# A change to a kernel

A Trainium2 kernel in Tile for eight cores. Each change is traced through the code before it is run; then its result is given, and at the end why.

## The inputs

From the reference program:

~~~python
D_MODEL = 1024
BATCH = 1
SEQ = 512
DEPTH = 2
CTX_LEN = 256
GRID_W = 64
N_MOD = 9
ATTN_WIDTH = 512
CONV_WIDTH = 256
FOURIER_WIDTH = 256
MIX_WIDTH = ATTN_WIDTH + CONV_WIDTH + FOURIER_WIDTH
N_HEADS = 4
HEAD_DIM = 64
V_DIM = 2 * HEAD_DIM
QK_WIDTH = N_HEADS * 2 * HEAD_DIM
V_WIDTH = N_HEADS * V_DIM
ATTN_IN = 2 * QK_WIDTH + V_WIDTH
CONV_IN = 2 * CONV_WIDTH
IN_WIDTH = ATTN_IN + CONV_IN + FOURIER_WIDTH
CONV_K = 31
FOURIER_GROUPS = 4
FOURIER_GDIM = FOURIER_WIDTH // FOURIER_GROUPS
D_FF = 2816
ROPE_BASE = 10000.0
ROT_AXIS = HEAD_DIM // 2
Q_BLOCK = 128
EPS = 1e-6
kernel_name = "hybrid_diffattn_conformer_fnet_macaron_dit"
~~~

The reference program's inputs, by name, type and shape, before any split over the cores:

~~~text
x: bfloat16 [1, 512, 1024]
c: bfloat16 [1, 1024]
ctx: bfloat16 [1, 256, 1024]
c_ctx: bfloat16 [1024]
w_ada: bfloat16 [2, 1024, 9216]
b_ada: bfloat16 [2, 9216]
g_ffn1: bfloat16 [2, 1024]
g_mix: bfloat16 [2, 1024]
g_ffn2: bfloat16 [2, 1024]
w_ffn1_gate: bfloat16 [2, 1024, 2816]
w_ffn1_up: bfloat16 [2, 1024, 2816]
w_ffn1_down: bfloat16 [2, 2816, 1024]
w_ffn2_gate: bfloat16 [2, 1024, 2816]
w_ffn2_up: bfloat16 [2, 1024, 2816]
w_ffn2_down: bfloat16 [2, 2816, 1024]
w_in: bfloat16 [2, 1024, 2304]
lambda_q1: bfloat16 [2, 64]
lambda_k1: bfloat16 [2, 64]
lambda_q2: bfloat16 [2, 64]
lambda_k2: bfloat16 [2, 64]
g_subln: bfloat16 [2, 128]
w_dw: bfloat16 [2, 31, 256]
b_dw: bfloat16 [2, 256]
g_conv_ln: bfloat16 [2, 256]
b_conv_ln: bfloat16 [2, 256]
w_pw: bfloat16 [2, 256, 256]
b_pw: bfloat16 [2, 256]
w_fourier: bfloat16 [2, 256, 256]
b_fourier: bfloat16 [2, 256]
w_out: bfloat16 [2, 1024, 1024]
g_final: bfloat16 [1024]
~~~

## The kernel

This version passes the check below. Parts that the changes do not touch are left out, as marked.

~~~python
import math
import ml_dtypes
import numpy as np
import concourse.bass as bass
from concourse import mybir
BF = mybir.dt.bfloat16
F32 = mybir.dt.float32
F16 = mybir.dt.float16
F32R = mybir.dt.float32r
ACT = mybir.ActivationFunctionType
OP = mybir.AluOpType
AX = mybir.AxisListType
FFT = 2
GROUPS = [list(range(8))]
EPS = 1e-6
CORES = ("core_a", "core_b", "hbm")
I32 = mybir.dt.int32
RC0 = 0.703952253
RC1 = 2.38924456
RC2 = 3.0 / (RC0 * RC0)
RK2 = (0.5 * RC0 ** 3) ** -2
ORDERED = {mybir.EngineType.PE, mybir.EngineType.Pool, mybir.EngineType.Activation, mybir.EngineType.DVE}
NTOK = {"L": 64, "C": 32}
def input_shard_spec():
    return {
        "c": (None, CORES),
        "c_ctx": (CORES,),
        "w_ada": (None, CORES, None),
        "w_ffn1_gate": (None, None, CORES),
        "w_ffn1_up": (None, None, CORES),
        "w_ffn1_down": (None, CORES, None),
        "w_ffn2_gate": (None, None, CORES),
        "w_ffn2_up": (None, None, CORES),
        "w_ffn2_down": (None, CORES, None),
    }
def _bf(a):
    return np.ascontiguousarray(a.astype(np.float32).astype(ml_dtypes.bfloat16))
def _fp(a):
    return np.ascontiguousarray(a.astype(np.float32))
def _hf(a):
    return np.ascontiguousarray(a.astype(np.float16))
def _tables():
# ... lines 43 to 63 left out
    t["ident16"] = _hf(np.eye(128))
    for nm, size in (("L", 512), ("C", 256)):
        k = np.outer(np.arange(size), np.arange(size)) % size
        a = 2 * np.pi * k / size
        both = np.stack([np.cos(a), np.sin(a)], 1) / math.sqrt(size)
        t["dft" + nm] = _hf(both.reshape(size // 128, 128, 2, size).transpose(1, 0, 2, 3))
    dt = np.zeros((128, 4, 64))
    for r in range(4):
# ... lines 72 to 79 left out
def kernel(tc, ins, outs):
    from contextlib import ExitStack
    with ExitStack() as es:
        _Kernel(tc, ins, outs, es).run()
def run(steps):
    for _ in steps:
        pass
def step(steps):
    for x in steps:
        if x != "op":
            return
def both(a, b):
    live = [a, b]
    while live:
        for g in list(live):
            if next(g, None) != "op":
                live.remove(g)
class _Kernel:
    def __init__(self, tc, ins, outs, es):
        self.tc, self.nc, self.ins, self.out = tc, tc.nc, ins, outs[0]
        self.const = es.enter_context(tc.sbuf_pool(name="const", bufs=1))
        self.wp = es.enter_context(tc.sbuf_pool(name="wp", bufs=1))
        self.ap = es.enter_context(tc.sbuf_pool(name="ap", bufs=1))
        self.pp = es.enter_context(tc.psum_pool(name="pp", bufs=2))
        self.gate = None
        self.hid, self.rcv, self.cm = {}, {}, {}
    def st(self, pool, shape, dt, name, bufs=1, tag=None):
        return pool.tile(shape, dt, name=name, tag=tag or name, bufs=bufs)
    def ps(self, tag="mm", shape=(128, 512), dt=F32):
        return self.pp.tile(list(shape), dt, name=tag, tag=tag, bufs=2 if tag == "mm" else 1)
    def ld(self, out, in_):
        d = self.nc.sync.dma_start(out=out, in_=in_)
        if self.gate is not None:
            self.tc.add_manual_dep(
                d.ins, self.gate.ins.name, mybir.DependencyInfo(mybir.DependencyClass.Sync, mybir.DependencyReason.DATA), reason="load window")
    def gated(self, inst, loads):
        if loads:
            self.gate = inst
            loads()
            self.gate = None
    def ps2(self, shape=(128, 2, 512)):
        return self.pp.tile(list(shape), F32, name="gu", tag="gu", bufs=2)
    def allgather(self, out, in_, name):
        with self.tc.collective(replica_groups=GROUPS, shared_outs=[out], sems=1, stream=name) as cc:
            (r,) = cc.sems
            inc = cc.remote_dma_broadcast_einops(out, in_, remote_sem=r, repeat="R p f -> S p R f")
            cc.wait_inc(r, inc, acquire=[out])
    def alltoall(self, out, in_, name):
        with self.tc.collective(replica_groups=GROUPS, shared_outs=[out], sems=1, stream=name) as cc:
            (r,) = cc.sems
            inc = cc.remote_dma_broadcast_einops(out, in_, remote_sem=r, rearrange="R p S f -> S p R f")
            cc.wait_inc(r, inc, acquire=[out])
    def setup(self):
        nc, ins = self.nc, self.ins
# ... lines 134 to 138 left out
        def table(name, pool=self.const, eng=None):
            a = tab[name]
            t = self.st(pool, list(a.shape), {"float32": F32, "float16": F16}.get(str(a.dtype), BF), "t_" + name)
            src = nc.inline_tensor(a, name="tab_" + name)
            if eng is None:
                self.ld(out=t[:], in_=src[:])
            else:
                eng.dma_start(out=t[:], in_=src[:])
            self.cst[name] = t
# ... lines 148 to 161 left out
        for a in range(2):
            nc.vector.memset(rows[a][:], 0.0)
            pos = 0
            for nm, l in lay[a]:
                src = ins[nm][:] if l is None else ins[nm][l]
                if len(src.shape) == 2:
                    nl = src.shape[1] // 128
                    src = src.rearrange("l (c p) -> (l c) p", p=128)
                    self.vcol[nm, 0], self.vcol[nm, 1] = (a, pos), (a, pos + nl)
                else:
                    src = src.rearrange("(c p) -> c p", p=128)
                    self.vcol[nm, l] = (a, pos)
                n = src.shape[0]
                vloads.append((rows[a][pos:pos + n, :], src))
# ... lines 176 to 182 left out
        xv = ins["x"][0].rearrange("(t p) f -> p t f", p=128)
        cv = ins["ctx"][0].rearrange("(t p) f -> p t f", p=128)
        for t in range(3):
            nc.sync.dma_start(out=xt[:, t], in_=xv[:, t])
# ... lines 187 to 191 left out
        def later():
            self.load_dw(0)
            self.load_ffn(0, 1, "ud")
            self.ld(out=c0[:], in_=cv[:, 0])
            self.ld(out=c1[:], in_=cv[:, 1])
            for st, nm in (("L", "x"), ("C", "ctx")):
                n = NTOK[st]
                t = self.st(self.wp, [n, 1024], BF, "own" + st, tag="wk" if st == "L" else "wq")
                self.ld(out=t[:], in_=ins[nm][0, bass.ds(self.pid * n, n), :])
                own[st] = t
            for o, src in vloads[4:]:
# ... lines 203 to 230 left out
        def vec(a):
            v = self.st(self.const, [128, 128], F32, f"vec{a}")
            p = self.ps("cv", [128, 128], BF)
            nc.tensor.transpose(p[:], rows[a][:], self.cst["ident"][:])
            nc.vector.tensor_copy(v[:], p[:])
            self.vec.append(v)
# ... lines 237 to 239 left out
        self.first_transpose("L", 1)
        self.do_mods(0, 0, later)
        self.first_rstd("L")
        self.cast_ffn()
# ... lines 244 to 252 left out
        def rest():
            vec(1)
            self.lam_setup()
            for st in ("L", "C"):
                n = NTOK[st]
                r = self.st(self.const, [128, 8, n], F32, "res" + st)
                p = self.ps("mm", [128, 8, n], BF)
                for k in range(8):
                    nc.tensor.transpose(p[:, k, :], own[st][:, k * 128:(k + 1) * 128], self.cst["ident"][0:n, 0:n])
                nc.vector.tensor_copy(r[:], p[:])
                self.res[st] = r
        self.rest = rest
    def v(self, nm, l, o=0, n=1):
        a, c = self.vcol[nm, l]
        return self.vec[a][:, c + o:c + o + n]
    def hT32(self, st, k):
        b = (1, 3, 5, 7, 10, 12, 14, 16)[k]
        return self.hT[st][:, b:b + 2].rearrange("p b k t -> p (b k t)").bitcast(F32R)
    def load_ada(self, l, i):
        t = self.st(self.wp, [128, 3072], BF, "wada")
        self.ld(out=t[:], in_=self.ins["w_ada"][l, :, i * 3072:(i + 1) * 3072])
        self.wada = getattr(self, "wada", {})
        self.wada[l, i] = t
    def load_ffn(self, l, i, what="gud"):
        ins = self.ins
# ... lines 278 to 292 left out
        nc, ins = self.nc, self.ins
        w = {}
        win = ins["w_in"][l]
        def cols(name, lo, n, dst):
            self.ld(out=dst, in_=win[:, lo].rearrange("(k p) n -> p k n", p=128))
# ... lines 298 to 322 left out
    def load_out(self, l):
        w = self.wmix[l]
        w["out"] = self.st(self.wp, [128, 8, 1024], BF, "wout")
        for k in range(0, 8, 2):
            self.ld(out=w["out"][:, k:k + 2], in_=self.ins["w_out"][l, k * 128:(k + 2) * 128].rearrange("(k p) n -> p k n", p=128))
    def lam_load(self):
        self.lamv = self.st(self.ap, [128, 4, 2, 64], BF, "lamv", tag="rcv2L")
        for i, nm in enumerate(("lambda_q1", "lambda_k1", "lambda_q2", "lambda_k2")):
            self.ld(out=self.lamv[:, i], in_=self.ins[nm][:, :].partition_broadcast(128))
    def lam_setup(self):
        nc, t = self.nc, self.lamv
# ... lines 334 to 353 left out
        nc.vector.tensor_scalar(out=self.leps[:], in0=self.leps[:], scalar1=EPS * RK2, scalar2=None, op0=OP.mult)
    def do_mods(self, l, i, loads=None):
        nc = self.nc
        w = self.wada[l, i]
        p = self.ps("cv")
        for c in range(24):
            nc.tensor.matmul(p[:, 4 * c:4 * c + 4], lhsT=w[:, c * 128:(c + 1) * 128], rhs=self.sc[:].rearrange("p a b -> p (a b)"), start=True, stop=True)
        part = self.st(self.ap, [128, 48], F32, "modpart")
        pv = p[:, 0:96].rearrange("p (c h j) -> p c h j", h=2, j=2)
        nc.vector.tensor_copy(part[:].rearrange("p (c j) -> p c j", j=2), pv[:, :, 0, :])
        last = nc.vector.tensor_tensor(out=part[:].rearrange("p (c j) -> p c j", j=2), in0=part[:].rearrange("p (c j) -> p c j", j=2), in1=pv[:, :, 1, :], op=OP.add)
        self.gated(last, loads)
        allp = self.st(self.ap, [128, 8, 48], F32, "modall", tag="fft", bufs=FFT)
        self.allgather(allp[:], part[:], "M")
        self.allp = allp
    def end_mods(self, l, i):
        nc, allp = self.nc, self.allp
        m = self.st(self.const, [128, 3, 8, 2], F32, f"mod{l}{i}")
        mf = m[:].rearrange("p a b c -> p (a b c)")
        nc.vector.tensor_reduce(out=mf, in_=allp[:].rearrange("p r c -> p c r"), axis=AX.X, op=OP.add)
        b = self.v("b_ada", l, i * 24, 24)
        m2 = m[:].rearrange("p a b c -> p (a b) c")
        for j in range(2):
            nc.vector.tensor_tensor(out=m2[:, :, j], in0=m2[:, :, j], in1=b, op=OP.add)
        g = self.v(("g_ffn1", "g_mix", "g_ffn2")[i], l, 0, 8)
        for j in range(2):
            nc.vector.scalar_tensor_tensor(out=m[:, 1, :, j], in0=m[:, 1, :, j], scalar=1.0, in1=g, op0=OP.add, op1=OP.mult)
        if i != 1:
            nc.vector.tensor_scalar(out=m[:, 2], in0=m[:, 2], scalar1=0.25, scalar2=None, op0=OP.mult)
        self.mods[l, i] = m
    def rstd(self, p, n, scale, name, eps=EPS, bufs=1, v=None):
        g = self.rstd_ops(p, n, scale, name, eps, bufs, v)
        while True:
            try:
                next(g)
            except StopIteration as e:
                return e.value
# ... lines 391 to 410 left out
    def squares(self, st, lo, hi):
        n, res = NTOK[st], self.res[st]
        if lo == 0:
            self.sq[st] = self.st(self.ap, [128, 8, n], F32R, "sq" + st)
        self.nc.scalar.activation(out=self.sq[st][:, lo:hi], in_=res[:, lo:hi], func=ACT.Square)
    def norm_rstd(self, st):
        nc, n = self.nc, NTOK[st]
        p = self.ps("nm")
        g = 256 // n
        for k in range(0, 8, g):
            nc.tensor.matmul(p[:, 0:256], lhsT=self.ones[:], rhs=self.sq[st][:, k:k + g], start=k == 0, stop=k + g == 8)
        s = self.st(self.ap, [128, n], F32, "rs_n" + st)
        nc.vector.tensor_reduce(out=s[:], in_=p[:, 0:256].rearrange("p (k t) -> p t k", t=n), axis=AX.X, op=OP.add)
        return self.rstd(s[:], n, 1.0 / 1024, "n" + st, v=s)
    def norm_gather(self, st, l, i, between=None, joint=None):
# ... lines 426 to 438 left out
        with self.tc.collective(replica_groups=GROUPS, shared_outs=outs + more, sems=len(outs + more), stream=st + "2") as cc:
# ... lines 440 to 442 left out
            def send(x):
                x = x.rearrange("p k t -> p (k t)")
                q = len(incs)
                incs.append(cc.remote_dma_broadcast_einops(outs[q], x, remote_sem=cc.sems[q], repeat="R p f -> S p R f"))
# ... lines 447 to 458 left out
            for q, inc in enumerate(incs):
                cc.wait_inc(cc.sems[q], inc, acquire=[outs[q]])
    def busy(self, k):
        p = self.ps("nm")
        for _ in range(k):
            self.nc.tensor.matmul(p[:], lhsT=self.diag[:, 0, 0, :], rhs=self.diag[:, 0, 0:4, :], start=True, stop=True)
    def first_squares(self, st):
        nc, xin = self.nc, self.xin[st]
        nt = len(xin)
        ss = self.st(self.const, [128, nt], F32, "ss" + st)
        for t in range(nt):
            junk = self.st(self.ap, [128, 1024], BF, "junk", tag="fft", bufs=FFT)
            if t % 2 == 0 and st == "L":
                nc.vector.scalar_tensor_tensor(out=junk[:], in0=xin[t], scalar=1.0, in1=xin[t], op0=OP.mult, op1=OP.mult, accum_out=ss[:, t:t + 1])
            else:
                nc.scalar.activation(out=junk[:], in_=xin[t], func=ACT.Square, accum_out=ss[:, t:t + 1])
        self.fs = getattr(self, "fs", {})
        self.fs[st] = [ss, None, {}, {}]
    def first_rstd(self, st):
        nc, nt = self.nc, len(self.xin[st])
        N = nt * 128
        r = self.rstd(self.fs[st][0][:], nt, 1.0 / 1024, "f" + st)
        pb = self.ps("nm")
        for t in range(nt):
            nc.tensor.matmul(pb[:, t * 128:(t + 1) * 128], lhsT=r[:, t:t + 1].to_broadcast([128, 128]), rhs=self.ident32[:], start=True, stop=True)
        rb = self.st(self.ap, [128, N], F32, "rb" + st, tag="xa" + st)
        nc.vector.tensor_copy(rb[:], pb[:, 0:N])
        self.fs[st][1] = rb
    def first_transpose(self, st, i):
        nc, xin = self.nc, self.xin[st]
        nt = len(xin)
        per = 8 // nt
        p = self.ps("mm", [128, per, nt * 128], BF)
        for k in range(per):
            for t in range(nt):
                nc.tensor.transpose(p[:, k, t * 128:(t + 1) * 128], xin[t][:, (i * per + k) * 128:(i * per + k + 1) * 128], self.cst["ident"][:])
        self.fs[st][2][i] = p
    def first_scale(self, st, i):
        nt = len(self.xin[st])
        N, per = nt * 128, 8 // nt
        g = i + (0 if st == "L" else 4)
        t = self.st(self.ap, [128, per, N], F32, f"xn{st}", tag="snd" if g % 2 else "rcv", bufs=3)
        self.nc.vector.tensor_tensor(
            out=t[:], in0=self.fs[st][2][i][:], in1=self.fs[st][1][:].unsqueeze(1).to_broadcast([128, per, N]), op=OP.mult)
        self.fs[st][3][i] = t
    def first_mod(self, st, i):
        nc = self.nc
        per = 8 // len(self.xin[st])
        m, j = self.mods[0, 0], 0 if st == "L" else 1
        for kk in range(per):
            k = i * per + kk
            x = self.fs[st][3][i][:, kk]
            if k % 2 == 0 or st == "C":
                nc.scalar.activation(out=self.hT32(st, k), in_=x, func=ACT.Identity, bias=m[:, 0, k, j:j + 1], scale=m[:, 1, k, j:j + 1])
            else:
                nc.vector.tensor_scalar(out=self.hT32(st, k), in0=x, scalar1=m[:, 1, k, j:j + 1], scalar2=m[:, 0, k, j:j + 1], op0=OP.mult, op1=OP.add)
# ... lines 515 to 527 left out
        def cast_down():
            nc.scalar.copy(out=da[:, 0], in_=d[:, 0])
            nc.vector.tensor_copy(da[:, 1], d[:, 1])
            nc.scalar.copy(out=db[0:96], in_=d[0:96, 2])
        self.cast_down = cast_down
        self.w32 = ([g32[:, k] for k in range(8)], [ua[:, k] for k in range(4)] + [ub[:, k] for k in range(4)], [da[:, 0], da[:, 1], db])
    def rhs(self, st, k):
        return self.hT[st][:, 1:9, k, :]
    def up(self, st, l, i, m, loads=None, mid=None):
        nc, n = self.nc, NTOK[st]
        N = 8 * n
# ... lines 539 to 558 left out
        def act():
            t = self.st(self.ap, [128, N], F32, "fft" + st, tag="fft", bufs=FFT)
            nc.scalar.activation(out=t[0:mw], in_=p[0:mw, 0, 0:N], func=ACT.Tanh, scale=0.5)
            nc.vector.scalar_tensor_tensor(out=t[0:mw], in0=t[0:mw], scalar=1.0, in1=p[0:mw, 0, 0:N], op0=OP.add, op1=OP.mult)
            nc.vector.scalar_tensor_tensor(out=hid[0:mw, m], in0=t[0:mw], scalar=0.0625, in1=p[0:mw, 1, 0:N], op0=OP.mult, op1=OP.mult)
        return act
    def pieces(self, st, l, i):
        return (2 if (l, i) == (0, 1) else 1) * (2 if st == "L" else 1)
    def landing(self, st, l, i, qs):
        pc = 8 // self.pieces(st, l, i)
        edt = F32 if (l, i) == (0, 1) else F16
        for q in qs:
            pool, tag, bufs = (self.wp, "wd", 1) if q == 3 else (self.ap, "rcv", 3)
            self.rcv[st, q] = self.st(pool, [128, 8, pc * NTOK[st]], edt, f"rcv{q}", tag=tag, bufs=bufs)
        return [self.rcv[st, q][:] for q in qs]
    def down(self, st, l, i, qs, vec=True, hooks={}, cc=None):
        nc, n = self.nc, NTOK[st]
        N = 8 * n
# ... lines 577 to 589 left out
        if True:
            incs = []
            for x, q in enumerate(qs):
                snd = self.st(self.ap, [128, 8, pc, n], edt, "snd", bufs=3)
                tiles = {}
                def part(c, ks):
                    if c not in tiles:
                        tiles[c] = self.ps(("mm", "mm", "cv")[c % 3])
                    p = tiles[c]
                    for k in ks:
                        kw = 128 if k < 2 else 96
                        nc.tensor.matmul(p[:, 0:N], lhsT=wd[k][0:kw, c * 128:(c + 1) * 128], rhs=hid[0:kw, k], start=k == 0, stop=k == 2)
# ... lines 602 to 618 left out
    def recv(self, st, l, i, q):
        nc = self.nc
        pc = 8 // self.pieces(st, l, i)
        rcv = self.rcv[st, q]
        nc.vector.tensor_tensor(out=rcv[:, 0:4], in0=rcv[:, 0:4], in1=rcv[:, 4:8], op=OP.add)
        nc.vector.tensor_tensor(out=rcv[:, 0:2], in0=rcv[:, 0:2], in1=rcv[:, 2:4], op=OP.add)
        r = self.res[st][:, q * pc:(q + 1) * pc].rearrange("p k t -> p (k t)")
        nc.vector.scalar_tensor_tensor(out=r, in0=rcv[:, 0], scalar=16.0, in1=r, op0=OP.mult, op1=OP.add)
        nc.vector.scalar_tensor_tensor(out=r, in0=rcv[:, 1], scalar=16.0, in1=r, op0=OP.mult, op1=OP.add)
        self.squares(st, q * pc, (q + 1) * pc)
    def ffn_pair(self, l, i, nxt, loads, before=None, after=None, diag=None, mid=None):
# ... lines 630 to 633 left out
        def step(m):
            if mid[m]:
                mid[m]()
# ... lines 637 to 651 left out
        a()
        self.do_mods(*nxt)
        a = up("L", l, i, 2, None, mid[4])
        fill[2]()
# ... lines 656 to 691 left out
        if pl == 4:
            self.busy(4)
        def tail_recv():
            for q in range(pcx):
                recv("C", l, i, q)
        def tail():
            tail_recv()
            self.norm_gather("C", *nxt)
        self.tail, self.tail_recv = tail, tail_recv
    def mix_weights(self, l):
        nc, w = self.nc, self.wmix[l]
        ab = self.st(self.wp, [64, 8, 256], F16, "ab")
        for h in range(2):
            p = self.ps2((64, 4, 256))
            for r in range(4):
                nc.tensor.matmul(p[:, r], lhsT=self.cst["dt"][:, r, :], rhs=w["f"][:, h, :], start=True, stop=True)
            nc.scalar.copy(out=ab[:, 4 * h:4 * h + 4], in_=p[:])
        w["ab"] = ab
        li = 0.8 - 0.6 * math.exp(-0.3 * l)
        gs = self.st(self.const, [128, 1], F32, f"gs{l}")
        nc.vector.tensor_scalar(out=gs[:], in0=self.v("g_subln", l), scalar1=1.0 - li, scalar2=None, op0=OP.mult)
        w["gs"] = gs
    def load_dw(self, l):
        self.wdw = self.st(self.wp, [31, 256], BF, "wdw")
        self.ld(out=self.wdw[:], in_=self.ins["w_dw"][l])
    def conv_diag(self, l):
        nc = self.nc
        wt = self.st(self.ap, [128, 2, 31], F32, "wdwT")
        dg = self.st(self.wp, [128, 2, 31, 128], BF, "diag")
        self.diag = dg
        taps = [(o, t) for o in range(2) for t in range(31)]
        def start():
            p = self.ps("cv", [128, 2, 32], BF)
            for o in range(2):
                nc.tensor.transpose(p[:, o, 0:31], self.wdw[:, o * 128:(o + 1) * 128], self.cst["ident"][0:31, 0:31])
            nc.vector.tensor_scalar(out=wt[:], in0=p[:, :, 0:31], scalar1=0.5, scalar2=None, op0=OP.mult)
        def fill(lo, hi):
            for x, (o, t) in enumerate(taps[lo:hi]):
                if x % 5 < 3:
                    nc.vector.tensor_scalar(out=dg[:, o, t], in0=self.cst["ident"][:], scalar1=wt[:, o, t:t + 1], scalar2=None, op0=OP.mult)
                else:
                    nc.scalar.activation(out=dg[:, o, t], in_=self.cst["ident"][:], func=ACT.Copy, scale=wt[:, o, t:t + 1])
        return [start, lambda: fill(0, 21), lambda: fill(21, 42), lambda: fill(42, 62)]
    def rope(self, p, n, tab, out):
        nc = self.nc
        t1 = self.st(self.ap, [128, n], F32, f"rope1{n}", tag="fft", bufs=FFT)
        t2 = self.st(self.ap, [128, n], F32, f"rope2{n}", tag="fft", bufs=FFT)
        nc.vector.stream_shuffle(out=t2[:], in_=p[:, 0:n], mask=[(i + 16) % 32 for i in range(32)])
        nc.vector.tensor_tensor(out=t1[:], in0=p[:, 0:n], in1=tab[:, 0, :], op=OP.mult)
        nc.vector.tensor_tensor(out=t2[:], in0=t2[:], in1=tab[:, 1, :], op=OP.mult)
        nc.vector.tensor_tensor(out=out, in0=t1[:], in1=t2[:], op=OP.add)
    def front(self, l, loads):
        nc, w = self.nc, self.wmix[l]
        parts = (1, 10) if l == 0 else (1,)
        def keys(p, st, b):
            for k in range(8):
                first = nc.tensor.matmul(p[:, 0:8 * NTOK[st]], lhsT=w["k"][:, k, :], rhs=self.hT[st][:, b:b + 8, k, :], start=k == 0 and b == 1, stop=k == 7 and b == parts[-1])
            return first
        def queries(p, st, b):
            n2 = NTOK[st] // 2
            for k in range(8):
                nc.tensor.matmul(p[:, 0:8 * n2], lhsT=w["q"][:, k, :], rhs=self.hT[st][:, b:b + 8, k, bass.ds(self.half * n2, n2)], start=k == 0 and b == 1, stop=k == 7 and b == parts[-1])
        def values(st):
            n = NTOK[st]
            nt = 8 * n // 128
            vx = self.st(self.ap, [128, nt, 160], F16, "V" + st)
            per = 128 // n
            p = self.ps2()
            for j in range(nt):
                for k in range(8):
                    for b in range(per):
                        nc.tensor.matmul(p[b * n:(b + 1) * n, j // 2, (j % 2) * 160:(j % 2) * 160 + 160], lhsT=self.hT[st][:, 1 + per * j + b, k, :], rhs=w["v"][:, k, :], start=k == 0, stop=k == 7)
            nc.scalar.copy(out=vx[:].rearrange("p (a b) d -> p a (b d)", b=2), in_=p[:, 0:nt // 2, 0:320])
            return vx
        conv = self.convL = self.conv("L", l)
        self.tail_recv()
        pk = self.ps()
        keys(pk, "L", 1)
        pq = self.ps()
        queries(pq, "L", 1)
        self.norm_gather("C", l, 1)
        vL = values("L")
        step(conv)
        step(conv)
        if l == 0:
            keys(pk, "L", 10)
            queries(pq, "L", 10)
        kL = self.st(self.ap, [128, 512], F32R, "KL")
        self.rope(pk, 512, self.cst["rope_k"], kL[:])
        step(conv)
        qL = self.st(self.ap, [128, 256], F32R, "QL")
        self.rope(pq, 256, self.cst["rope_q"], qL[:])
        pk = self.ps()
        kC = self.st(self.ap, [128, 256], F32R, "KC")
        last = keys(pk, "C", 1)
        if l == 0:
            pq = self.ps()
            queries(pq, "C", 1)
        vC = values("C")
        if l == 0:
            last = keys(pk, "C", 10)
            queries(pq, "C", 10)
        self.gated(last, loads)
        nc.scalar.copy(out=kC[:], in_=pk[:, 0:256])
        qC = None
        if l == 0:
            qC = self.st(self.ap, [128, 128], F32R, "QC")
            nc.scalar.copy(out=qC[:], in_=pq[:, 0:128])
        return (kL, vL), qL, (kC, vC), qC
    def attention(self, st, l, qt, kvs):
        nc, n = self.nc, NTOK[st]
        n2 = n // 2
        nq = 8 * n2
        nk = sum(x[2] for x in kvs)
        nkt = nk // 128
        pT = self.st(self.ap, [128, nkt, nq], F16, "pT" + st, tag="hid" + st)
        ex = {}
        def soft(q, i):
            s = self.ps2()
            sf = s[:].rearrange("p a b -> p (a b)")
            lo = 0
            for kt, _, kn in kvs:
                nc.tensor.matmul(sf[:, lo:lo + kn], lhsT=qt[64 * i:64 * i + 64, q * 128:(q + 1) * 128], rhs=kt[64 * i:64 * i + 64, :], start=True, stop=True)
                lo += kn
            mx = self.st(self.ap, [128, 1], F32, f"mx{i}", bufs=2)
            nc.vector.tensor_reduce(out=mx[:], in_=sf[:, 0:nk], axis=AX.X, op=OP.max)
            nc.vector.tensor_scalar(out=mx[:], in0=mx[:], scalar1=-0.125, scalar2=None, op0=OP.mult)
            if (q, i) == (1, 1):
                e = self.st(self.ap, [128, 768], F16, "pe11", tag="sqL")
            else:
                e = self.st(self.ap, [128, 768], F16, f"pe{i}", bufs=3, tag="pe")
            z = self.st(self.ap, [128, 1], F32, f"z{i}", bufs=2)
            nc.scalar.activation(out=e[:, 0:nk], in_=sf[:, 0:nk], func=ACT.Exp, scale=0.125, bias=mx[:], accum_out=z[:])
            ex[q, i] = (e, z)
        def scale(q):
            dz = []
            for i, f in ((0, self.lsc), (1, self.lam)):
                z = ex[q, i][1]
                nc.vector.reciprocal(out=z[:], in_=z[:])
                nc.vector.tensor_tensor(out=z[:], in0=z[:], in1=f[:, l:l + 1], op=OP.mult)
                d = self.st(self.ap, [128, 128], F16, f"dz{i}", bufs=2)
                nc.vector.tensor_scalar(out=d[:], in0=self.cst["ident16"][:], scalar1=z[:], scalar2=None, op0=OP.mult)
                dz.append(d)
            ex[q] = dz
        def flip(q):
            for lo in range(0, nkt, 3):
                m = min(3, nkt - lo)
                pt = self.ps("mm", (128, m, 128))
                for t in range(m):
                    for i in range(2):
                        nc.tensor.matmul(pt[:, t, :], lhsT=ex[q, i][0][:, (lo + t) * 128:(lo + t + 1) * 128], rhs=ex[q][i][:], start=i == 0, stop=i == 1)
                dst = pT[:, lo:lo + m, q * 128:(q + 1) * 128]
                if lo:
                    nc.scalar.copy(out=dst, in_=pt[:])
                else:
                    nc.vector.tensor_copy(dst, pt[:])
        soft(0, 0)
        soft(0, 1)
        yield
        if st == "L":
            soft(1, 0)
            scale(0)
            soft(1, 1)
            yield
            flip(0)
            scale(1)
            yield
            flip(1)
        else:
            scale(0)
            yield
            flip(0)
        yield
        nqt = nq // 128
        po = self.ps()
        pov = po[:, 0:nq].rearrange("p (q d) -> p q d", d=128)
        ss = self.st(self.ap, [128, nqt], F32, "oss" + st)
        sq = self.st(self.ap, [128, 128], F32, "osq")
        for q in range(nqt):
            t = 0
            for _, vx, kn in kvs:
                for jj in range(kn // 128):
                    nc.tensor.matmul(pov[:, q], lhsT=pT[:, t, q * 128:(q + 1) * 128], rhs=vx[:, jj, 0:128], start=t == 0, stop=t == nkt - 1)
                    t += 1
            nc.scalar.activation(out=sq[:], in_=pov[:, q], func=ACT.Square, accum_out=ss[:, q:q + 1])
        yield
        r = yield from self.rstd_ops(ss[:], nqt, 1.0 / 128, "o" + st, eps=self.leps[:, l:l + 1])
        on = self.st(self.ap, [128, nqt, 128], F16, "on" + st)
        pt = self.ps("mm", [128, nqt, 128], F16)
        for q in range(nqt):
            nc.vector.tensor_scalar(out=on[:, q], in0=pov[:, q], scalar1=r[:, q:q + 1], scalar2=None, op0=OP.mult)
        yield
        for q in range(nqt):
            nc.tensor.transpose(pt[:, q], on[:, q], self.cst["ident16"][:])
        nc.vector.tensor_scalar(
            out=self.snd2[st][:, :, 0:n2], in0=pt[:].rearrange("p q (s t) -> p (q s) t", t=n2), scalar1=self.wmix[l]["gs"][:], scalar2=None, op0=OP.mult)
    def fourier(self, st, vx):
        nc, n = self.nc, NTOK[st]
        N = 8 * n
        tab = self.cst["dft" + st]
        p = self.ps("cv")
        nt = N // 128
        for j in range(nt):
            for a in range(2):
                nc.tensor.matmul(p[32 * a:32 * a + 32, 0:N], lhsT=vx[:, j, 128:160], rhs=tab[:, j, a, :], start=j == 0, stop=j == nt - 1)
        nc.scalar.copy(out=self.snd2[st][0:64, :, n // 2:n // 2 + n], in_=p[0:64, 0:N].rearrange("p (s t) -> p s t", s=8))
    def conv(self, st, l):
        nc, n, w = self.nc, NTOK[st], self.wmix[l]
        W = n + 32
        hx = self.st(self.ap, [128, 8, W], F16, "hx" + st, tag="hx")
        hT = self.hT[st]
        def blk(d, lo, sz):
            return hT[:, bass.ds(self.pid + d, 1), :, lo:lo + sz].rearrange("p o k t -> p (o k) t")
        copy = nc.scalar.copy
        copy(out=hx[:, :, 0:16], in_=blk(0, n - 16, 16))
        copy(out=hx[:, :, 16:16 + n], in_=blk(1, 0, n))
        copy(out=hx[:, :, 16 + n:W], in_=blk(2, 0, 16))
        yield
        y = self.st(self.ap, [128, 2, W], F16, "cy" + st, tag="cy")
        for o in range(2):
            if o:
                yield
            p = self.ps("cv")
            pa, pg = p[:, 0:W], p[:, 256:256 + W]
            for k in range(8):
                nc.tensor.matmul(pa, lhsT=w["conv"][:, k, o * 128:(o + 1) * 128], rhs=hx[:, k, :], start=k == 0, stop=k == 7)
            for k in range(8):
                nc.tensor.matmul(pg, lhsT=w["conv"][:, k, 256 + o * 128:256 + (o + 1) * 128], rhs=hx[:, k, :], start=k == 0, stop=k == 7)
            th = self.st(self.ap, [128, W], F32, "cth" + st, tag="cth")
            nc.scalar.activation(out=th[:], in_=pg, func=ACT.Tanh, scale=0.5)
            nc.vector.scalar_tensor_tensor(out=y[:, o], in0=th[:], scalar=1.0, in1=pa, op0=OP.add, op1=OP.mult)
        yield
        yc = self.st(self.ap, [128, 2, n], F32, "cyc" + st, tag="cyc")
        p = self.ps("cv")
        for o in range(2):
            for t in range(31):
                nc.tensor.matmul(p[:, o * n:(o + 1) * n], lhsT=self.diag[:, o, t, :], rhs=y[:, o, 1 + t:1 + t + n], start=t == 0, stop=t == 30)
            if o == 0 and st == "L":
                yield
            nc.vector.tensor_scalar(out=yc[:, o], in0=p[:, o * n:(o + 1) * n], scalar1=self.v("b_dw", l, o), scalar2=None, op0=OP.add)
        yield
        mean = self.st(self.ap, [128, n], F32, "cmean", tag="cmean")
        pm = self.ps("cv")
        for o in range(2):
            nc.tensor.matmul(pm[:, 0:n], lhsT=self.ones32[:], rhs=yc[:, o], start=o == 0, stop=o == 1)
        nc.vector.tensor_scalar(out=mean[:], in0=pm[:, 0:n], scalar1=1.0 / 256, scalar2=None, op0=OP.mult)
        nc.vector.tensor_tensor(out=yc[:], in0=yc[:], in1=mean[:].unsqueeze(1).to_broadcast([128, 2, n]), op=OP.subtract)
        sq = self.st(self.ap, [128, 2, n], F32, "csq" + st, tag="csq")
        nc.scalar.activation(out=sq[:], in_=yc[:], func=ACT.Square)
        yield
        pv = self.ps("nm")
        for o in range(2):
            nc.tensor.matmul(pv[:, 0:n], lhsT=self.ones32[:], rhs=sq[:, o], start=o == 0, stop=o == 1)
        yield
        r = yield from self.rstd_ops(pv[:, 0:n], n, 1.0 / 256, "c" + st)
        nc.vector.tensor_tensor(out=yc[:], in0=yc[:], in1=r[:].unsqueeze(1).to_broadcast([128, 2, n]), op=OP.mult)
        for o in range(2):
            nc.vector.tensor_scalar(out=yc[:, o], in0=yc[:, o], scalar1=self.v("g_conv_ln", l, o), scalar2=self.v("b_conv_ln", l, o), op0=OP.mult, op1=OP.add)
        yield
        th = self.st(self.ap, [128, 2, n], F32, "cth2" + st, tag="cth2")
        nc.scalar.activation(out=th[:], in_=yc[:], func=ACT.Tanh, scale=0.5)
        s = self.st(self.ap, [128, 2, n], F16, "cs" + st, tag="cs")
        nc.vector.scalar_tensor_tensor(out=s[:], in0=th[:], scalar=1.0, in1=yc[:], op0=OP.add, op1=OP.mult)
        yield
        cm = self.st(self.ap, [128, 2, n], F16, "cm" + st)
        for o in range(2):
            p = self.ps("cv")
            for k in range(2):
                nc.tensor.matmul(p[:, 0:n], lhsT=w["pw"][:, k, o * 128:(o + 1) * 128], rhs=s[:, k], start=k == 0, stop=k == 1)
            nc.vector.tensor_scalar(out=cm[:, o], in0=p[:, 0:n], scalar1=0.5, scalar2=self.v("b_pw", l, o), op0=OP.mult, op1=OP.add)
        self.cm[st] = cm
    def mix_out(self, st, l):
        nc, n, w = self.nc, NTOK[st], self.wmix[l]
        n2 = n // 2
        j = 0 if st == "L" else 1
        rcv = self.st(self.ap, [128, 8, n2 + n], F16, "rcv2" + st)
        self.alltoall(rcv[:], self.snd2[st][:], f"{st}3")
        yield
        cm = self.cm[st]
        fm = self.st(self.ap, [128, 2, n], F16, "fm" + st)
        for o in range(2):
            p = self.ps("cv")
            for r in range(8):
                nc.tensor.matmul(p[:, 0:n], lhsT=w["ab"][:, r, o * 128:(o + 1) * 128], rhs=rcv[0:64, r, n2:n2 + n], start=r == 0, stop=r == 7)
            nc.vector.tensor_scalar(out=fm[:, o], in0=p[:, 0:n], scalar1=self.v("b_fourier", l, o), scalar2=None, op0=OP.add)
        yield
        p = self.ps()
        pv = p[:, 0:8 * n].rearrange("p (c t) -> p c t", c=8)
        for c in range(8):
            cs = slice(c * 128, (c + 1) * 128)
            for o in range(2):
                nc.tensor.matmul(pv[:, c], lhsT=w["out"][:, 4 + o, cs], rhs=cm[:, o], start=o == 0, stop=False)
            for h in range(4):
                nc.tensor.matmul(pv[:, c], lhsT=w["out"][:, h, cs], rhs=rcv[:, 2 * h:2 * h + 2, 0:n2], start=False, stop=False)
            for o in range(2):
                nc.tensor.matmul(pv[:, c], lhsT=w["out"][:, 6 + o, cs], rhs=fm[:, o], start=False, stop=o == 1)
        g = self.mods[l, 1]
        tm = self.st(self.ap, [128, 8, n], F32, "mo" + st, tag="xa" + st)
        for lo in (0, 4):
            ks = slice(lo, lo + 4)
            nc.vector.tensor_tensor(out=tm[:, ks], in0=pv[:, ks], in1=g[:, 2, ks, j:j + 1].to_broadcast([128, 4, n]), op=OP.mult)
            nc.vector.tensor_tensor(out=self.res[st][:, ks], in0=self.res[st][:, ks], in1=tm[:, ks], op=OP.add)
            self.squares(st, lo, lo + 4)
    def mix(self, l, loads):
        kL, qL, kC, qC = self.front(l, loads)
        att = self.attention("L", l, qL, [(kL[0], kL[1], 512), (kC[0], kC[1], 256)])
        step(att)
        step(self.convL)
        step(att)
        step(att)
        step(self.convL)
        step(att)
        self.fourier("L", kL[1])
        step(att)
        step(self.convL)
        step(self.convL)
        both(att, self.convL)
        run(att)
        self.busy(4)
        out = self.mix_out("L", l)
        step(out)
        run(self.convL)
        self.do_mods(l, 2)
        step(out)
        if l:
            self.end_mods(l, 2)
            run(out)
            self.norm_gather("L", l, 2, between=lambda: self.busy(16))
            return None
        if True:
            conv = self.conv("C", l)
            step(conv)
            att = self.attention("C", l, qC, [(kC[0], kC[1], 256)])
            step(att)
            step(att)
            self.end_mods(l, 2)
            run(out)
            step(att)
            self.norm_gather("L", l, 2)
            step(att)
            step(conv)
            step(conv)
            self.fourier("C", kC[1])
            step(att)
        outC = self.mix_out("C", l)
        def fin():
            run(att)
            step(outC)
        def conv2():
            step(conv)
            step(conv)
        def norm(joint):
            self.norm_gather("C", l, 2, None, joint)
        return [fin, lambda: step(conv), conv2, lambda: run(conv), lambda: step(outC), lambda: run(outC), norm]
    def run(self):
        nc = self.nc
        def w1():
            self.load_mix(0)
            self.load_ffn(0, 2, "gu")
            self.load_ada(0, 2)
        def w2():
            self.table("dftL", self.wp)
            self.load_out(0)
            self.load_ffn(0, 2, "d")
            self.load_ada(1, 0)
        def w3():
            self.load_dw(1)
            self.load_ffn(1, 1, "gu")
            self.load_ada(1, 1)
        def w4():
            self.load_ffn(1, 1, "d")
            self.load_mix(1)
        def w5():
            self.load_out(1)
            self.load_ada(1, 2)
            self.load_ffn(1, 2)
        def first_c():
            self.first_squares("C")
            self.first_rstd("C")
            for i in range(2):
                self.first_transpose("C", i)
                self.first_scale("C", i)
                self.first_mod("C", i)
            self.rest()
        with self.tc.manual_schedule(engines=ORDERED):
            self.setup()
            self.ffn_pair(0, 1, (0, 1), w1, after=first_c, diag=0)
            mid = self.mix(0, w2)
            self.ffn_pair(0, 2, (1, 0), w3, mid=mid)
            self.ffn_pair(1, 1, (1, 1), w4, before=self.tail, diag=1)
            self.mix(1, w5)
            for m in range(3):
                self.up("L", 1, 2, m)()
            self.down("L", 1, 2, [0, 1])
            for q in range(2):
                self.recv("L", 1, 2, q)
        r = self.norm_rstd("L")
        y = self.st(self.ap, [128, 8, 64], F32, "fy", tag="xaL")
        yb = self.st(self.ap, [128, 8, 64], BF, "fyb", tag="hL")
        ot = self.st(self.ap, [64, 1024], BF, "ot", tag="hidL")
        og = self.st(self.wp, [64, 8, 1024], BF, "og", tag="wout")
        nc.vector.tensor_tensor(out=y[:], in0=self.res["L"][:], in1=self.v("g_final", None, 0, 8).unsqueeze(2).to_broadcast([128, 8, 64]), op=OP.mult)
        for lo in (0, 4):
            ks, fs = slice(lo, lo + 4), slice(lo * 128, lo * 128 + 512)
            nc.vector.tensor_tensor(out=yb[:, ks], in0=y[:, ks], in1=r[:].unsqueeze(1).to_broadcast([128, 4, 64]), op=OP.mult)
            p = self.ps("mm", [64, 512], BF)
            for k in range(4):
                nc.tensor.transpose(p[:, k * 128:(k + 1) * 128], yb[:, lo + k, :], self.cst["ident"][:])
            (nc.vector.tensor_copy if lo else nc.scalar.copy)(out=ot[:, fs], in_=p[:])
            self.allgather(og[:, :, fs], ot[:, fs], f"L{lo // 4}")
            nc.sync.dma_start(out=self.out[0].rearrange("(r t) f -> t r f", r=8)[:, :, fs], in_=og[:, :, fs])
~~~

## The check

Each version is built for the chip and then run in the instruction-level simulator with its race detector on. The run must end, and the outputs must be finite and agree with the reference within bounds. A version can fail by a data race, a semaphore race, a deadlock, NaN or inf, wrong values, a read of memory that it has not written, or a refusal by the build. The simulator fills memory that was never written with NaN and refuses most reads of bytes that still belong to an earlier tile. Tile gives a tile its slot at its first write; tiles of one tag take their slots in the order in which the code first writes them, while other ready work may be reordered; a deadlock over slots is found when the kernel is built. The race detector takes semaphore waits and drains, with what follows from them, as order. Queue order serves between TensorE's matmuls and transposes, except in the row-tile case below; on another engine it does not order a compute instruction's write after an earlier compute instruction's read, whatever the distance. It also counts as data races, when nothing orders them, two engines on one PSUM bank and 32-partition quadrant, reads included; two matmuls from different row tiles of one tiling mode into one bank and quadrant; and two Pool instructions in which different Q7 cores both read or both write the same 16 partitions, the cores being counted from each operand's start partition. A wait on an engine's compute instruction covers its earlier compute instructions. Most reads of SBUF or PSUM bytes last written under another tensor's name are refused, padding included.

## Change 1, to the kernel above

~~~diff
--- before.py
+++ after.py
@@ -889,7 +889,7 @@
         nc, n = self.nc, NTOK[st]
         N = 8 * n
         tab = self.cst["dft" + st]
-        p = self.ps("cv")
+        p = self.ps("nm")
         nt = N // 128
         for j in range(nt):
             for a in range(2):
@@ -999,19 +999,17 @@
         step(self.convL)
         step(att)
         step(att)
+        self.fourier("L", kL[1])
+        step(att)
+        step(att)
         step(self.convL)
         step(att)
-        self.fourier("L", kL[1])
-        step(att)
-        step(self.convL)
-        step(self.convL)
-        both(att, self.convL)
         run(att)
-        self.busy(4)
         out = self.mix_out("L", l)
         step(out)
+        self.do_mods(l, 2)
         run(self.convL)
-        self.do_mods(l, 2)
+        self.busy(4)
         step(out)
         if l:
             self.end_mods(l, 2)
~~~

### Trace

1. The diff, in order.
 - `fourier`: `p = self.ps("cv")` becomes `self.ps("nm")`. Both tags have one slot of [128,512] F32, one bank; no PSUM growth. It applies to both the "L" and "C" calls.
 - `mix`, first additions: `self.fourier("L", kL[1])` and two `step(att)` now come before the second `step(self.convL)`.
 - `mix`, removals: the old fourier place, one `step(att)`, two `step(self.convL)`, `both(att, self.convL)` and `busy(4)` go.
 - `do_mods(l, 2)` now precedes `run(self.convL)`, and `busy(4)` follows it. Touched: cv, nm, `modpart`, tag `fft`, stream "M".

2. Segments of conv "L", cut at plain yields: S1 hx copies; S2 and S3 the two gate halves; S4 `p = self.ps("cv")` and the o=0 taps; S5 the o=0 evacuation, o=1 taps, second evacuation; S6 mean (cv) and square; S7 `pv = self.ps("nm")`; S8 rstd and affine; S9 tanh; S10 `cm` (cv). `front` runs S1 to S3.
 Attention "L": A1 soft 00, 01; A2 soft 10, scale 0, soft 11; A3 flip 0, scale 1; A4 flip 1; A5 `po` and squares; A6 rstd and `on`; A7 transposes and `snd2`.

3. New order: A1, S4, A2, A3, fourier, A4, A5, S5, A6, A7, alltoall, do_mods, S6 to S10, busy, `step(out)`. Every conv and attention segment still runs once: `run(att)` gives A7, and `run(self.convL)` exhausts S6 to S10.

4. Does a cv tile get requested while S4's is open? S4 writes cv and yields before `nc.vector.tensor_scalar(out=yc[:, o]...`. With PE and DVE in program order, a cv write between S4 and S5 would wait for a read that comes later. Between them stand A2, A3, fourier, A4 and A5. Attention uses `ps2()` and mm only, and fourier now uses nm. The change to nm is exactly what keeps this from becoming a slot cycle.

5. Is nm free for fourier "L"? The last nm owners before it are `norm_rstd` within `norm_gather("C", l, 1)`, read at once by `tensor_reduce`, and any `busy`, which has no reader. Conv's nm opens only at S7, after fourier's `nc.scalar.copy`. S7 and S8 then run inside one `run`, so `pv` is read before `busy(4)` asks for nm. No cycle.

6. Fourier "C" in layer 0: convC S1, attention, `norm_gather("L", l, 2)`, two conv steps (S2, S3), then fourier. Conv "C" has not reached its nm tile, and fourier's copy is emitted before `mid` resumes conv. In `ffn_pair`, partly left out, the fourier call does not appear in `mid`; closed.

7. Are the operands legal on nm? Outputs `p[32 * a:32 * a + 32, 0:N]` lie in two quadrants with K=128, N=512 or 256: one bank. The Trainium skill's PSUM page says `first_mm` clears a bank by the quadrants written, so the a=0 and a=1 groups, interleaved over j, stay independent. The row tile is full height, as it is for the other nm matmuls. The copy reads `p[0:64, 0:N]`, all written.

8. mm slots: A3 takes two (nkt=6, two groups of 3), A4 two more, each evacuated in its segment. A5 takes `po`, A6 takes `pt`; `po` is read in A6 and `pt` in A7. S5 between them uses cv only. Two slots suffice.

9. SBUF tags: `pe11` on sqL is read in A4, before `squares` rewrites sqL in `mix_out`. `pT` is read in A5. `cy` is last read in S5 and conv "C" writes it later. `yc` persists from S5 to S8 across attention; "cyc" has no other writer there.

10. do_mods before S6: cv was closed by S5's second evacuation. do_mods fills columns 0 to 95 and its two DVE reads follow; S6's `pm` waits for them, all earlier in order. `modall` takes one fft slot, last used by `rope` in `front`; S6 to S10 show no fft tile. (`rstd_ops` is left out; its tags cannot be seen.) `self.allp` is not overwritten before `end_mods(l, 2)`.

11. Collectives: alltoall on "L3" still precedes "M", on all cores alike, and nothing between them issued another collective before. Alltoall's source: `snd2` columns from fourier and A7 are both emitted before `step(out)`. `end_mods` still comes after do_mods, so the M wait has the same partner.

12. Loads: `wada[l, 2]` is read earlier than before, so `load_ada(1, 0)` frees sooner. `dftL` is the first load of `w2`, gated on the last keys matmul in `front`, which precedes fourier; Tile orders its landing before the matmul. For l=1 it is already resident.

13. `cm`: S10 writes `self.cm["L"]` before the second `step(out)`, which reads `cm = self.cm[st]`. `busy` reads `diag`, still intact. The final fm tile on cv follows S10's evacuations.

14. Weighing: the riskiest access is fourier's nm tile written while S4's cv tile is open; `pv = self.ps("nm")` occurring only in S7, after fourier's copy, closes it. No fault was found; the residue is in left-out `rstd_ops` and `ffn_pair`. The forecast is that the version passes.

Verdict before the run: it passes the check (chance of passing: 90 in 100).

### Result

The version passed the check.

## Why change 1 passed

A near version deadlocked:

~~~text
concourse.bass_interp.DeadlockException: Deadlock detected!
Tile cv_1298 (needed by I-1299, InstMatmult from kernel.py::896) is waiting for a slot of tag 'cv' (without tag= or offset=, a tile's tag is its name) of pool 'pp' (bufs=1); all of that tag's slots are held by cv_1216.
Tile wada_1191 (needed by I-1192, InstDMACopy from kernel.py::111) is waiting for a slot of tag 'wada' (without tag= or offset=, a tile's tag is its name) of pool 'wp' (bufs=1); all of that tag's slots are held by wada_371.
If the tiles on a line above must be live at the same time, raise bufs= for their tag or give some of them another tag.
[cut]
~~~

From that version to this one:

~~~diff
--- before.py
+++ after.py
@@ -890,5 +890,5 @@
         N = 8 * n
         tab = self.cst["dft" + st]
-        p = self.ps("cv")
+        p = self.ps("nm")
         nt = N // 128
         for j in range(nt):
@@ -1008,7 +1008,7 @@
         out = self.mix_out("L", l)
         step(out)
+        self.do_mods(l, 2)
         run(self.convL)
         self.busy(4)
-        self.do_mods(l, 2)
         step(out)
         if l:
~~~

The place most likely to break is the `cv` tag, which `ps` gives `bufs=1`. The change moves `fourier("L", ...)` between two conv steps. The first opens `p = self.ps("cv")` and issues the o=0 taps. The second evacuates o=0, writes the o=1 taps into the same tile and evacuates again. PE is in `ORDERED`, so fourier's matmuls stand on PE ahead of the o=1 taps.

With fourier on `cv`, its first matmul needs a slot that is freed only after those later taps and their DVE reads: a cycle. `p = self.ps("nm")` breaks it. Conv takes `nm` only at `pv`, after fourier's `nc.scalar.copy`, and its reader follows in the same `run`.

The near version shows this: `cv_1298`, needed by `InstMatmult` I-1299, waits while `cv_1216` holds the slot. `cv_1298` is fourier's tile and `cv_1216` very likely the taps' tile; the message does not name the code that opened it. The `wada` line is likely a consequence: the load waits for `do_mods`, stuck behind PE. The `do_mods` move also separates the versions, but it lies after the cycle; alone it is not run.

The one-slot rule and the order come from the code, the held slot from the message.

On a chip. No chip run of this version is shown, and a pass in the simulator leaves that open.

The trace in hindsight. Step 4 decided it: a `cv` write between S4 and S5 "would wait for a read that comes later", and the change to `nm` avoids it. The near version's message bears this out.

Two slips. Step 8: "A6 takes `pt`". Tile gives a slot at first write, and the first `nc.tensor.transpose(pt[:, q]` comes after the yield, in A7; the count of two mm slots still suffices. Step 9 lets `yc` end at S8, but S9 still reads it, in the tanh and as `in1=yc[:]`; no other `cyc` tile is written before that, so its conclusion stands. The other recounts hold: nkt=6 gives two flip groups, and `do_mods` fills 24·4=96 columns.

Steps 5 (`norm_gather`), 6 (`ffn_pair`) and 10 (`rstd_ops`) leaned on left-out lines; the pass settles those doubts for the simulator's check.

To carry over. When a call is moved between two steps of a generator that keeps a single-slot PSUM tile open across its yield, with PE writes to that tile still to come, check that the moved call asks for another tag whose last reader is already issued, or raise `bufs` for the tag, since in-order PE otherwise waits on a release queued behind it.
